# A change to a kernel

A Trainium2 kernel in raw Bass. Each change is traced through the code before it is run; then its result is given, and at the end why.

## The inputs

From the reference program:

~~~python
D_MODEL = 1024
BATCH = 1
SEQ = 512
DEPTH = 1
N_META = 16
GRID_W = 64
NA_WIN_ROWS = 8
NA_WIN_COLS = 16
NA_HEADS = 8
NA_HEAD_DIM = 64
NA_WIDTH = NA_HEADS * NA_HEAD_DIM
GLA_HEADS = 4
GLA_DK = 64
GLA_DV = 128
GLA_KW = GLA_HEADS * GLA_DK
GLA_VW = GLA_HEADS * GLA_DV
GLA_GATE_RANK = 16
GLA_GATE_TAU = 16.0
GLA_CHUNK = 64
MIX_WIDTH = NA_WIDTH + GLA_VW
IN_COLS = 3 * NA_WIDTH + 2 * GLA_KW + 2 * GLA_VW + 2 * GLA_GATE_RANK
D_FF = 2816
CONV_W = 3
RMS_EPS = 1e-6
HEAD_DIM = 64
ATTN_Q_HEADS = D_MODEL // (2 * HEAD_DIM)
ATTN_KV_HEADS = ATTN_Q_HEADS // 4
ATTN_GROUP = ATTN_Q_HEADS // ATTN_KV_HEADS
ATTN_WIDTH = ATTN_Q_HEADS * HEAD_DIM
KV_WIDTH = ATTN_KV_HEADS * HEAD_DIM
WINDOW = 128
BLOCK = 128
ROPE_THETA = 500000.0
ROT_DIM = HEAD_DIM // 4
RWKV_HEADS = D_MODEL // (2 * HEAD_DIM)
RWKV_WIDTH = RWKV_HEADS * HEAD_DIM
DECAY_RANK = 64
ICLR_RANK = 64
GATE_RANK = 128
N_BRANCH = 2
D_FF_2 = 4 * D_MODEL
PLE_DIM = 256
NORM_EPS = 1e-6
GN_EPS = 64e-5
O_Q = 0
def setup_inputs(seed=0):
    out = dict(first_inputs(seed))
    for name, value in second_inputs(seed + 1).items():
        if name != "x":
            out[name + "_2"] = value
    return out
def setup_inputs(seed=0):
    import zlib
    import numpy as np
    out = dict(_drawn_inputs(seed))
    spreads = {}
    factors = {'ffn_conv_b': 3.225,
     'norm_mix_2': 3.439,
     'q_norm_2': 8.0,
     'k_norm_2': 8.0,
     'sink_2': 8.0,
     'w2_2': 6.412,
     'k_k_2': 38.4,
     'k_a_2': 4.629,
     'lnx_w_2': 43.816,
     'lnx_b_2': 64.0,
     'norm_ple_2': 200.0,
     'norm_ffn_2': 8.0,
     'p_2': 6.623,
     'w_ple_gate_2': 8.0,
     'w_ple_2': 6.61}
    for name, (base, spread) in spreads.items():
        noise = np.random.default_rng([zlib.crc32(name.encode()), seed]).standard_normal(out[name].shape)
        drawn = base * np.exp(spread * noise) if base else spread * noise
        out[name] = __import__('jax').numpy.asarray(drawn.astype(out[name].dtype))
    for name, factor in factors.items():
        out[name] = (out[name] * factor).astype(out[name].dtype)
    return out
~~~

## The kernel

This version passes the check below. Parts that the changes do not touch are left out, as marked.

~~~python
import numpy as np
import concourse.bass as bass
from concourse import mybir
from contextlib import ExitStack
F32 = mybir.dt.float32
F32R = mybir.dt.float32r
U8 = mybir.dt.uint8
ALU = mybir.AluOpType
ACT = mybir.ActivationFunctionType
X = mybir.AxisListType.X
P = 128
D = 1024
KT = D // P
META = 16
GRID = 512
# ... lines 16 to 18 left out
SLOT = 256
# ... lines 20 to 31 left out
HD = 64
NB = GRID // P
WINDOW = 128
ROT = 8
RW_FI = 4
NCH = GRID // CH
GN_EPS = 64e-5
# ... lines 39 to 47 left out
N_PARAMS = _at
# ... lines 49 to 63 left out
def shape_constants():
# ... lines 65 to 67 left out
        table, to = (CONSTS, c) if name in CONSTS else (CONSTS2, c2)
# ... lines 69 to 97 left out
    for k in range(LEVELS):
        block = (p >> (k + 1)) == (f >> (k + 1))
        m[:, 0, k] = block & ((p >> k) % 2 == 1) & ((f >> k) % 2 == 0)
        m[:, 1, k] = block & ((p >> k) % 2 == 0) & ((f >> k) % 2 == 1)
# ... lines 102 to 105 left out
class Phase:
    def __init__(self, n0, c0, count, tiles, before):
        self.n0, self.c0, self.count, self.tiles, self.before = n0, c0, count, tiles, before
        self.more = False
    def done(self, j):
        return self.c0 + self.tiles * (j + 1)
    def end(self):
        return self.done(self.count - 1)
    def done_before(self, j):
        if past(j, 1):
# ... lines 116 to 127 stand in the diff
        self.tile_done = sem("tile_done")
        self.tile_free = sem("tile_free")
        self.phases = []
    def phase(self, count, tiles=2):
        before = self.phases[-1] if self.phases else None
        p = Phase(before.n0 + before.count if before else 0, before.end() if before else 0, count, tiles, before)
        if before:
            before.more = True
        self.phases.append(p)
        return p
def each_slot(eng, ph, body):
    def peeled(j):
        body(j, (ph.n0 + j) // 2, (ph.n0 + j) % 2)
    head = 2 + ph.n0 % 2
    pairs = (ph.count - head - 1) // 2
    if pairs < 2:
        for j in range(ph.count):
            peeled(j)
        return
    for j in range(head):
        peeled(j)
    with eng.Fori(0, pairs) as i:
        for r in range(2):
            body(head + 2 * i + r, (ph.n0 + head) // 2 + i, r)
    for j in range(head + 2 * pairs, ph.count):
        peeled(j)
def load_phase(sp, R, ph, src, size=KT * SLOT):
    def load(j, q, r):
        if past(ph.n0, 2) or past(j, 2 - ph.n0):
            sp.wait_ge(R.split, 2 * q + r - 1)
        sp.dma_start(R.raw[:, r, 0:size], src[bass.ds(j, 1), :, :].rearrange("o p n -> p (o n)")).then_inc(R.loaded[r], 16)
    each_slot(sp, ph, load)
def hi_slot(act, nc, R, q, r, free, size=KT * SLOT):
    act.wait_ge(R.loaded[r], 16 * q + 16)
    if free is not None:
        act.wait_ge(R.tile_done, free)
    nc.scalar.activation(R.hi[:, r, 0:size], R.raw[:, r, 0:size], ACT.Copy).then_inc(R.hi_done, 1)
# ... lines 165 to 168 left out
def lo_slot(dve, nc, R, q, r, size=KT * SLOT):
    dve.wait_ge(R.hi_done, 2 * q + r + 1)
    nc.vector.tensor_tensor(R.lo[:, r, 0:size], R.raw[:, r, 0:size], R.hi[:, r, 0:size].bitcast(F32),
                            ALU.subtract).then_inc(R.split, 1)
# ... lines 173 to 177 left out
    nc.tensor.matmul(out, w_hi, u_hi, start=start, stop=False)
    nc.tensor.matmul(out, w_lo, u_hi, start=False, stop=False)
    return nc.tensor.matmul(out, w_hi, u_lo, start=False, stop=stop)
# ... lines 181 to 190 left out
def gemm_slot(pe, nc, R, ph, j, q, r, u_hi, u_lo, outs, rows=range(KT), cols=SLOT, ready=None, then=None):
    pe.wait_ge(R.split, 2 * q + r + 1)
    for m in range(ph.tiles):
        place = (r * ph.tiles + m) % len(outs)
        t = ph.tiles * j + m
        if past(j, (len(outs) + ph.tiles - 1) // ph.tiles) or (isinstance(t, int) and t >= len(outs)):
            pe.wait_ge(R.tile_free, ph.c0 + t - len(outs) + 1)
        elif m == 0 and isinstance(j, int) and j == 0 and ph.c0:
            pe.wait_ge(R.tile_free, ph.c0)
        for part, (out, tok) in enumerate(outs[place]):
            for k, row in enumerate(rows):
                if ready and part == 0 and isinstance(t, int) and t == 0:
                    pe.wait_ge(ready[0], ready[1] + k + 1)
                at = k * cols + m * P
                last = three_pass(nc, out, R.hi[:, r, at:at + P], R.lo[:, r, at:at + P],
                                  u_hi[:, row, tok], u_lo[:, row, tok], k == 0, k == len(rows) - 1)
        last.then_inc(R.tile_done, 1)
        if then:
            then(m)
def norm_square(act, nc, x, sq, free, squared, tokens, loaded):
    for k in range(KT):
        if k % 2 == 0:
            act.wait_ge(loaded[k // 2], 16)
# ... lines 214 to 222 left out
def add_squares(pool, nc, sq, total, squared, added, n=0, count=KT - 1):
    for k in range(count):
        pool.wait_ge(squared, KT * n + k + 1)
        if k:
            pool.wait_ge(added, count * n + k)
            nc.gpsimd.tensor_tensor(total, total, sq[:, k % 2, :], ALU.add).then_inc(added, 1)
# ... lines 229 to 232 left out
        last = nc.tensor.matmul(out[0:n, j:j + 1], sq[:, n * j:n * j + n], C("ones")[:, 0:1], start=start and j == 0, stop=stop and j == groups - 1)
# ... lines 234 to 238 left out
        last = nc.tensor.matmul(out[:, c0:c0 + n], C("ones")[0:n, :], diag[0:n, j, :], start=True, stop=True)
    return last
def on_diagonal(dve, nc, C, diag, values, n, groups):
    return nc.vector.tensor_tensor(diag[0:n], C("ident")[0:n, 0:n].unsqueeze(1).broadcast_to([n, groups, n]),
                                   values.unsqueeze(2).broadcast_to([n, groups, n]), ALU.mult)
# ... lines 244 to 249 left out
def mixer_block(nc, io, C, PV, h, h_place, block, R, phases, u_hi, u_lo, acc):
    with ExitStack() as ctx:
        def sem(name):
            return nc.alloc_semaphore(f"m_{name}")
        def sb(name, shape, dt=F32):
            return ctx.enter_context(nc.sbuf_tensor(f"m_{name}", shape, dt))
# ... lines 256 to 280 left out
        bank = ctx.enter_context(nc.psum_tensor("m_bank", [P, 8, 512], F32))
# ... lines 282 to 289 left out
        T, TG = L // 6, 6
# ... lines 291 to 293 left out
        up = at_flat[0:33, 0:512]
# ... lines 295 to 330 left out
        up_loaded, ones_row, cleared = sem("up_loaded"), sem("ones_row"), sem("cleared")
# ... lines 332 to 441 left out
        def _(pe):
# ... lines 443 to 488 left out
            def raw(t):
# ... lines 490 to 1163 left out
def ffn_block(nc, io, C, PV, h, rms, block, R, into, out, groups, u_hi, u_lo, acc, before):
    with ExitStack() as ctx:
        def sem(name):
            return nc.alloc_semaphore(f"f_{name}")
        def sb(name, shape, dt=F32):
            return ctx.enter_context(nc.sbuf_tensor(f"f_{name}", shape, dt))
        def column(name, k=0):
            return PV[:, bass.ds(PARAMS[name][0] + k, 1)]
        places = [range(0, 8), [8, 0, 1, 2, 3, 4, 5, 6], [7, 0, 1, 2, 3, 4]]
        y_hi, y_lo = sb("y_hi", [P, 9, GRID], F32R), sb("y_lo", [P, 9, GRID], F32R)
        h_sq = sb("h_sq", [P, 2, L])
        T, TG = L // 6, 6
        diag = sb("diag", [P, TG, T])
        stat = sb("stat", [P, 2, TG])
# ... lines 1178 to 1180 left out
        bank = ctx.enter_context(nc.psum_tensor("f_bank", [P, 8, 512], F32))
# ... lines 1182 to 1188 left out
        outs = [[(bank[:, 2 * t + i, 0:part + 1], halves[i]) for i in range(2)] for t in range(4)]
# ... lines 1190 to 1199 left out
        psquared, scaled, added = (sem(x) for x in ("psquared", "scaled", "added"))
# ... lines 1201 to 1396 left out
def attention_block(nc, io, C, PV, h, zr, attn_t, rw_t, q_t, shift, small, c2, recurrent, gate_pre, rms, block, R, qkv, mixed, gates,
                    u_hi, u_lo, acc, cleared, before):
    with ExitStack() as ctx:
        def sem(name):
            return nc.alloc_semaphore(f"a_{name}")
        def sb(name, shape, dt=F32):
            return ctx.enter_context(nc.sbuf_tensor(f"a_{name}", shape, dt))
# ... lines 1404 to 1421 left out
        bank = ctx.enter_context(nc.psum_tensor("a_bank", [P, 8, 512], F32))
# ... lines 1423 to 1431 left out
        scaled, added, u_hi_done, u_done, x_squared, x_summed = (
            sem(x_) for x_ in ("scaled", "added", "u_hi_done", "u_done", "x_squared", "x_summed"))
# ... lines 1434 to 1455 left out
        R_, K_ = 0, RW_FI
# ... lines 1457 to 1497 left out
        def _(pe):
# ... lines 1499 to 1536 left out
            def products():
                for g in range(TILES):
# ... lines 1539 to 1542 left out
                    for k in range(KT):
                        at = k * SLOT + m * P
                        w_hi, w_lo = R.hi[:, r, at:at + P], R.lo[:, r, at:at + P]
# ... lines 1546 to 1563 left out
                    nc.tensor.transpose(bank[:, b, j * P:j * P + P], tok[:, t, j * P:j * P + P], C("ident"))
                nc.tensor.transpose(bank[:, b + 1, 0:P], tok[:, t, 512:640], C("ident")).then_inc(tq, 1)
# ... lines 1566 to 1590 left out
                    last = nc.tensor.transpose(bank[:, i % 2, c:c + P], s[:, i % 2, c:c + P], C("ident"))
# ... lines 1592 to 1605 left out
                    last = nc.tensor.transpose(bank[:, b, f * P:f * P + P], tok[:, t, f * P:f * P + P], C("ident"))
# ... lines 1607 to 1627 left out
                        last = nc.tensor.transpose(out[0:2 * RW_FI, t * P:t * P + P], w.length[:, at:at + 2 * RW_FI], C("ident"))
# ... lines 1629 to 1779 left out
        def _(dve):
# ... lines 1781 to 1832 left out
            def mixed_tile(g, split=True):
# ... lines 1834 to 1853 left out
                if g == 14:
# ... lines 1855 to 1861 left out
                    nc.vector.tensor_copy(w.selector.rearrange("p (a b) -> p a b", b=HD),
                                          C("ident")[0:2 * RW_FI, 0:2].unsqueeze(2).broadcast_to([2 * RW_FI, 2, HD])).then_inc(w.sem["sel_done"], 1)
# ... lines 1864 to 1871 left out
            def opening(i):
                if i == SUMS:
                    dve.wait_ge(w.sem["sg_done"], 1)
                    nc.vector.tensor_tensor_scan(w.cum, w.reset, w.sg, 0.0, ALU.mult, ALU.add).then_inc(w.sem["summed"], 1)
                    dve.wait_ge(w.sem["side_read"], 2)
                elif i == SUMS + 1:
                    dve.wait_ge(w.sem["summed"], 1)
                    nc.vector.tensor_tensor(w.before, w.cum, w.sg, ALU.subtract).then_inc(w.sem["c_done"], 1)
# ... lines 1880 to 1882 left out
                    nc.vector.reciprocal(w.length, w.length).then_inc(w.sem["krec"], 1)
                    nc.vector.tensor_scalar(w.kdir, w.rate, w.kah[:, 0:1], w.ka1[:, 0:1], ALU.mult, ALU.add).then_inc(w.sem["kd1"], 1)
# ... lines 1885 to 1889 left out
                elif i == LAST:
                    dve.wait_ge(w.sem["kk_done"], 1)
                    dve.wait_ge(w.sem["kd1"], 1)
                    nc.vector.tensor_tensor(w.kdir, w.kdir, zr[:, K_, :], ALU.mult).then_inc(w.sem["kd_done"], 1)
                    nc.vector.scalar_tensor_tensor(w.rate, w.rate, 1.0, rw_t[:, 0, :], ALU.add, ALU.mult).then_inc(w.sem["kd_done"], 1)
# ... lines 1895 to 1903 left out
            def copy_pt(i):
                c0 = keys(i // 8)[1]
                dve.wait_ge(p_done, i + 1)
                nc.vector.reciprocal(rden[:, i:i + 1], den[:, i:i + 1]).then_inc(r_done, 1)
# ... lines 1908 to 1911 left out
            for i in range(NI):
# ... lines 1913 to 1918 left out
                nc.vector.tensor_tensor(s[:, i % 2, c0:3 * P], bank[:, 4 + i % 2, c0:3 * P],
                                        const2("band")[:, b0:b0 + P * len(ks)], ALU.add).then_inc(s_read, 1)
                dve.wait_ge(s_read, i + 1)
                dve.wait_ge(s_sink, i + 1)
                nc.vector.tensor_reduce(nm[:, i % 2:i % 2 + 1], s[:, i % 2, c0:], X, ALU.max, negate=True).then_inc(mx_done, 1)
# ... lines 1924 to 1939 left out
class Pair:
    def __init__(self, first, second):
        self.parts = (first, second)
# ... lines 1943 to 1946 left out
class Recurrent:
# ... lines 1948 to 1955 left out
    def __init__(self, nc, zr, rw_t, acc, c2, scaled, shift, small, levels, masks):
        self.sem = {n: nc.alloc_semaphore(f"r_{n}") for n in self.NAMES}
        row = lambda k: acc[:, k, 0:GRID]
        self.zr, self.rw_t, self.scaled, self.levels, self.masks = zr, rw_t, scaled, levels, masks
        self.sg, self.rate, self.cum, self.before, self.e_neg, self.kdir = (row(k) for k in range(6))
        self.bz = acc[:, 6:8, 0:GRID]
        self.squares = (row(6), row(7), row(5), row(4))
        self.level_in = acc[:].rearrange("p a b -> p (a b)")[:, 2 * L:2 * L + 2 * LEVELS * CH]
        at, n = CONSTS2["scan"]
        self.reset = c2[:, at:at + n]
        self.lora = shift[:, :, 0:GRID]
        self.selector = small[0:2 * RW_FI, 0:P]
        self.length = small[:, P:P + 2 * RW_FI * NB]
        at = P + 2 * RW_FI * NB
        self.ka1, self.kah = small[:, at:at + RW_FI], small[:, at + RW_FI:at + 2 * RW_FI]
# ... lines 1971 to 1977 stand in the diff
            return ctx.enter_context(nc.sbuf_tensor(f"r_{name}", shape, dt))
        def column(name, k=0):
            at = PARAMS[name][0] + k
            return PV[:, at:at + 1]
        NU = 2 * RW_FI
        unit = lambda u: (u // 2, u % 2)
        KAPPA = float(np.exp(-0.5))
        zr, rw_t, levels, masks = w.zr, w.rw_t, w.levels, w.masks
        reset, lora, ka1, kah, half_w0, half_a0 = w.reset, w.lora, w.ka1, w.kah, w.half_w0, w.half_a0
        sg, rate, cum, before_sum, e_neg, kdir, bz = w.sg, w.rate, w.cum, w.before, w.e_neg, w.kdir, w.bz
        e_pos = cum
        lora_g = kdir
        r_s, a_s, b_s, k_s = (Pair(w.scaled[:, k, :], sb(n, [P, GRID])) for k, n in enumerate(("r_s", "a_s", "b_s", "k_s")))
# ... lines 1991 to 1999 left out
        stat = sb("stat", [P, 2, NB, 8])
        inverse_t, selector = sb("inverse_t", [2 * RW_FI, GRID]), sb("selector", [2 * RW_FI, GRID])
        bank = ctx.enter_context(nc.psum_tensor("r_bank", [P, 8, 512], F32))
# ... lines 2003 to 2011 left out
        step_done, step_add, state_done, y_done, y_sum, mean, centred, ysq, var, gstd, grs, yn, yt, scaled, gl_done, with_bonus, rw_done = (
            sem(n) for n in ("step_done", "step_add", "state_done", "y_done", "y_sum", "mean", "centred", "ysq", "var",
                             "gstd", "grs", "yn", "yt", "scaled", "gl_done", "with_bonus", "rw_done"))
        tiles = lambda a: a.rearrange("p (a b) -> p a b", a=NB)
# ... lines 2016 to 2032 left out
        R_, K_, V_ = 0, RW_FI, 2 * RW_FI
        lora_at = lambda u: 9 * u - 2 if u else 0
        turn_at = lambda u: 9 * u + 2
        keys_at = lambda u: 9 * u + (9 if u + 1 < NU else 7)
# ... lines 2037 to 2046 stand in the diff
                if n >= 2:
                    pe.wait_ge(side_read, n - 1)
                return bank[:, 6 + n % 2, :]
            def lora_products(u):
                fi, d = unit(u)
                nc.tensor.matmul(side(lora_at(u)), lora[0:64, d, fi * P:fi * P + P], zr[0:64, 12, :], start=True, stop=True).then_inc(side_done, 1)
                nc.tensor.matmul(side(lora_at(u) + 1), lora[64:128, d, fi * P:fi * P + P], zr[64:128, 12, :], start=True, stop=True).then_inc(side_done, 1)
# ... lines 2054 to 2066 left out
            def turn(u, first, last_one):
# ... lines 2068 to 2074 left out
                        last = nc.tensor.transpose(tile(out, t), tile(src, t), C("ident"))
                    last.then_inc(side_done, 1)
                if d == 1 and last_one == 3:
                    out = side(turn_at(u) + 4)
                    nc.tensor.matmul(out, C("head_ones"), bz[:, 0, :], start=True, stop=False)
                    nc.tensor.matmul(out, C("head_ones"), bz[:, 1, :], start=False, stop=True).then_inc(side_done, 1)
# ... lines 2081 to 2135 left out
            def keys_values(u):
                fi, d = unit(u)
                out = [side(keys_at(u)), side(keys_at(u) + 1)]
                block_products(lambda hh, half, t: out[hh][swap(hh, half), t * HD:t * HD + HD],
                               lambda hh, half, t: ak_t[hp(half), hh, t, :],
                               lambda hh, half, t: v_tm[hp(half), fi % 2, t, hh * HD:hh * HD + HD]).then_inc(side_done, 2)
# ... lines 2142 to 2195 left out
                last = nc.tensor.transpose(bank[0:2 * RW_FI, 0, t * P:t * P + P], w.length[:, 2 * RW_FI * t:2 * RW_FI * t + 2 * RW_FI], C("ident"))
# ... lines 2197 to 2228 left out
            for t in range(NB):
                if t >= 2:
                    pe.wait_ge(y_sum, 2 * (t - 1))
                for half in range(2):
# ... lines 2233 to 2235 left out
                    for fi in range(RW_FI):
                        for par in range(2):
                            for d, f in dirs:
                                last = nc.tensor.matmul(bank[hp(half), 2 + 2 * (t % 2) + par, fi * HD:fi * HD + HD],
                                                        zr[hp(par), (R_, K_)[d] + fi, tk], s[hp(par), f, 4 * d + fi, :],
                                                        start=(d, f) == dirs[0], stop=(d, f) == dirs[-1])
# ... lines 2242 to 2256 stand in the diff
                fi, d = unit(u)
                if u:
                    act.wait_ge(tt_done, 4 * u)
                n = lora_at(u)
                act.wait_ge(side_done, n + 1)
                nc.scalar.activation(sg[:], bank[:, 6 + n % 2, :], ACT.Tanh, scale=0.5, bias=half_w0[:, 4 * d + fi:4 * d + fi + 1]).then_inc(side_read, 1)
                act.wait_ge(side_done, n + 2)
                nc.scalar.activation(rate[:], bank[:, 7 - n % 2, :], ACT.Tanh, scale=0.5, bias=half_a0[:, 4 * d + fi:4 * d + fi + 1]).then_inc(side_read, 1)
                act.wait_ge(side_read, n + 1)
                nc.scalar.activation(sg[:], sg[:], ACT.Identity, scale=0.5, bias=0.5).then_inc(sg_done, 1)
# ... lines 2267 to 2304 left out
            nc.scalar.activation(inverse_t[:], bank[0:2 * RW_FI, 0, :], ACT.Copy).then_inc(inv_read, 1)
            for u in range(NU):
# ... lines 2307 to 2311 left out
                for dst in (x_t, x):
                    nc.scalar.activation(blocks(dst[:]), eight(mask("ident")), ACT.Copy).then_inc(x_init, 1)
                if u + 1 < NU:
                    rates(u + 1)
                for k in range(1, LEVELS):
# ... lines 2317 to 2320 left out
                    if k == 3 and u + 1 < NU:
                        decays(u + 1)
                    if k == NX and u + 1 < NU:
# ... lines 2324 to 2341 stand in the diff
            def sums(u):
                fi, d = unit(u)
                dve.wait_ge(sg_done, u + 1)
                if u:
                    dve.wait_ge(e_done, 3 * u)
                nc.vector.tensor_tensor_scan(cum[:], reset[:], sg[:], 0.0, ALU.mult, ALU.add).then_inc(summed, 1)
            def decay_sums(u):
# ... lines 2349 to 2352 left out
                else:
# ... lines 2354 to 2356 left out
                    nc.vector.tensor_tensor(cum[:], before_sum[:], sg[:], ALU.add).then_inc(c_done, 1)
            def directed_rate(u):
                fi, d = unit(u)
                dve.wait_ge(side_read, lora_at(u) + 2)
                nc.vector.tensor_scalar(kdir[:], rate[:], kah[:, fi:fi + 1], ka1[:, fi:fi + 1], ALU.mult, ALU.add).then_inc(kd1, 1)
            def directed(u):
# ... lines 2363 to 2365 left out
                nc.vector.tensor_tensor(kdir[:], kdir[:], zr[:, K_ + fi, :], ALU.mult).then_inc(kd_done, 1)
                nc.vector.scalar_tensor_tensor(rate[:], rate[:], 1.0, rw_t[:, fi, :], ALU.add, ALU.mult).then_inc(kd_done, 1)
            def scale_keys(u):
# ... lines 2369 to 2373 left out
                nc.vector.scalar_tensor_tensor(a_s[:, d, :], rw_t[:, fi, :], -1.0, before_sum[:], ALU.mult, ALU.mult).then_inc(tt_done, 1)
# ... lines 2375 to 2385 left out
            def scale_reads(u):
                fi, d = unit(u)
                nc.vector.tensor_tensor(r_s[:, d, :], zr[:, R_ + fi, :], e_pos[:], ALU.mult).then_inc(tt_done, 1)
            def bonus(u):
                fi, d = unit(u)
                dve.wait_ge(side_read, turn_at(u) + 5)
                nc.vector.tensor_tensor(rw_t[:, fi, :], bz[:, 0, :], zr[:, V_ + fi, :], ALU.mult).then_inc(bonus_done, 1)
# ... lines 2393 to 2413 left out
            def late(u):
# ... lines 2415 to 2419 left out
                nc.vector.tensor_tensor(by_half(zr[:, (R_, K_)[d] + fi, :]), two(0, 0), by_half(r_s[:, d, :]), ALU.add).then_inc(rp_read, 1)
                nc.vector.tensor_tensor(gi[:, :, 4 * d + fi, :].rearrange("p (t h) f -> p h t f", h=2), two(0, W), both(mask("ident")),
                                        ALU.add).then_inc(g_read, 1)
                dve.wait_ge(y0_done, u + 1)
                if d == 0:
                    dve.wait_ge(bonus_done, fi + 1)
                    nc.vector.tensor_copy(zr[:, V_ + fi, :], bank[:, 4, :]).then_inc(y0_read, 1)
                else:
                    dve.wait_ge(y0_read, u)
                    nc.vector.tensor_tensor(zr[:, V_ + fi, :], bank[:, 4, :], zr[:, V_ + fi, :], ALU.add).then_inc(y0_read, 1)
# ... lines 2430 to 2444 left out
            nc.vector.tensor_copy(selector[:].rearrange("p (a b) -> p a b", b=HD),
                                  C("ident")[0:2 * RW_FI, 0:2 * RW_FI].unsqueeze(2).broadcast_to([2 * RW_FI, 2 * RW_FI, HD])).then_inc(sel_done, 1)
# ... lines 2447 to 2476 left out
            for step in range(NCH - 1):
                for d in range(2):
# ... lines 2479 to 2481 left out
                    if step:
                        dve.wait_ge(step_done, 2 * (step - 1) + d + 1)
                        nc.vector.tensor_tensor(at, bank[:, d, 0:256].rearrange("p (a b) -> p a b", a=4), at, ALU.add).then_inc(step_add, 1)
                        dve.wait_ge(step_add, 2 * (step - 1) + d + 1)
                    nc.vector.tensor_tensor(at, at, pc[:, c, us].unsqueeze(2).broadcast_to([P, 4, HD]), ALU.mult).then_inc(state_done, 1)
            y = lambda t: zr[:, V_:V_ + RW_FI, t * P:t * P + P].rearrange("p a (b c) -> p a b c", b=2)
# ... lines 2488 to 2493 stand in the diff
                    src = bank[:, 2 + 2 * (t % 2) + par, 0:256].rearrange("p (a b) -> p a b", a=4)
                    nc.vector.tensor_tensor(y(t)[:, :, par, :], src, y(t)[:, :, par, :], ALU.add).then_inc(y_sum, 1)
                dve.wait_ge(y_sum, 2 * t + 2)
                nc.vector.tensor_reduce(per_head(0, t), y(t), X, ALU.add).then_inc(mean, 1)
                dve.wait_ge(mean, 2 * t + 1)
# ... lines 2499 to 2518 stand in the diff
        def sb(name, shape, dt=F32):
            return ctx.enter_context(nc.sbuf_tensor(f"g_{name}", shape, dt))
# ... lines 2521 to 2527 stand in the diff
        ff1, ff2 = [], []
        for _ in range(GROUPS):
            ff1.append(R.phase(4))
            ff2.append(R.phase(4))
        ple = R.phase(1, 8)
        pgate = R.phase(4)
# ... lines 2534 to 2541 stand in the diff
        sq_sum, rs, diag = rows[:, 0, :], rows[:, 1, :], rows[:, 2, :].rearrange("p (a b) -> p a b", a=NB)
        stat_t = sb("stat", [P, NB])
        stat = stat_t[:]
        bank = ctx.enter_context(nc.psum_tensor("g_bank", [P, 8, 512], F32))
        whole = slice(0, GRID)
        outs = [[(bank[:, b, :], whole)] for b in range(4)]
# ... lines 2548 to 2551 left out
        split_hi, split_lo, gate_open, both, m_hi, m_done = (
            sem(n) for n in ("split_hi", "split_lo", "gate_open", "both", "m_hi", "m_done"))
# ... lines 2554 to 2556 left out
        branches = (attn_t, rw_t)
        flat = lambda a, t: a[:, bass.ds(t, 1), :].rearrange("p o n -> p (o n)")
        block = ctx.enter_context(nc.Block())
        @block.sync
        def _(sp):
# ... lines 2562 to 2568 stand in the diff
            each_slot(sp, up, load_up)
            sp.dma_start(p_raw[:], io["p"]).then_inc(p_loaded, 16)
            load_phase(sp, R, out, io["w_out"])
# ... lines 2572 to 2580 left out
        @block.gpsimd
# ... lines 2582 to 2587 left out
        def _(pe):
# ... lines 2589 to 2596 left out
            def products(ph, hi, lo, rows=range(KT), cols=SLOT, ready=None, then=None):
                each_slot(pe, ph, lambda j, q, r: gemm_slot(pe, nc, R, ph, j, q, r, hi, lo, outs, rows, cols, ready,
# ... lines 2599 to 2602 left out
            def after_ple(j, m):
                if m == 3:
                    sums(2)
# ... lines 2606 to 2614 stand in the diff
                products(ff2[g], u_hi, u_lo, ready=(relu_done, KT * g))
            pe.wait_ge(p_done, 1)
            products(ple, p_hi, p_lo, range(2), D, then=after_ple)
            products(pgate, y_hi, y_lo, ready=(u_done, KT), then=after_gate)
        @block.scalar
        def _(act):
            def squares(n, ph):
                def tile(t):
                    act.wait_ge(R.tile_free, ph.c0 + t + 1)
                    nc.scalar.activation(y_hi[:, t, :], x[:, t, :], ACT.Copy, scale=gain(NORMS[n], t)).then_inc(u_hi_done, 1)
                    if t >= 2:
                        act.wait_ge(sq_added, (KT - 1) * (n - 1) + t - 1)
                    nc.scalar.activation(sq[:, t % 2, :], x[:, t, :], ACT.Square).then_inc(squared, 1)
# ... lines 2628 to 2632 left out
                each_slot(act, ph, slot)
                tile(KT - 2)
                tile(KT - 1)
            def norm(n):
                act.wait_ge(tok_sum, n)
                nc.scalar.activation(stat, bank[:, 4, 0:NB], ACT.Sqrt, scale=1.0 / D, bias=EPS).then_inc(tok_std, 1)
                act.wait_ge(row_done, n)
# ... lines 2640 to 2648 stand in the diff
                for t in range(4 * j, 4 * j + 4):
                    nc.scalar.activation(branch[:, t, :], branch[:, t, :], ACT.Sigmoid).then_inc(gate_open, 1)
                if j >= 2:
                    for t in range(4 * (j - 2), 4 * (j - 2) + 4):
                        act.wait_ge(both, t + 1)
                        nc.scalar.activation(u_hi[:, t, :], branch[:, t, :], ACT.Copy).then_inc(m_hi, 1)
            each_slot(act, up, up_slot)
            act.wait_ge(p_loaded, 16)
            nc.scalar.activation(p_hi[:], p_raw[:], ACT.Copy).then_inc(p_hi_done, 1)
# ... lines 2658 to 2681 left out
        def _(dve):
            def norm(n):
                dve.wait_ge(tok_std, n)
                nc.vector.reciprocal(stat, stat).then_inc(tok_rs, 1)
                dve.wait_ge(tok_rs, n)
                on_diagonal(dve, nc, C, diag, stat, P, NB).then_inc(tok_diag, 1)
            def add_to_x(ph, n=None):
                def low(t):
                    dve.wait_ge(u_hi_done, KT * (n - 1) + t + 1)
                    nc.vector.scalar_tensor_tensor(y_lo[:, t, :], x[:, t, :], gain(NORMS[n], t), y_hi[:, t, :].bitcast(F32),
                                                   ALU.mult, ALU.subtract).then_inc(u_done, 1)
                def slot(j, q, r):
                    lo_next(dve, nc, R, ph, j, q, r)
                    for m in range(2):
                        t = 2 * j + m
                        dve.wait_ge(R.tile_done, ph.c0 + t + 1)
                        nc.vector.tensor_tensor(x[:, t, :], bank[:, (2 * r + m) % 4, :], x[:, t, :], ALU.add).then_inc(R.tile_free, 1)
                        if n and t:
                            low(t - 1)
                each_slot(dve, ph, slot)
# ... lines 2702 to 2711 stand in the diff
                    t = 4 * j + m
                    dve.wait_ge(R.tile_done, up.c0 + t + 1)
                    dve.wait_ge(gate_open, t + 1)
                    nc.vector.tensor_tensor(branch[:, t, :], bank[:, m, :], branch[:, t, :], ALU.mult).then_inc(R.tile_free, 1)
                if j >= 2:
                    for t in range(4 * (j - 2), 4 * (j - 2) + 4):
                        dve.wait_ge(R.tile_free, up.c0 + KT + t + 1)
                        nc.vector.tensor_tensor(branch[:, t, :], branch[:, t, :], branch[:, KT + t, :], ALU.add).then_inc(both, 1)
                    for t in range(4 * (j - 2), 4 * (j - 2) + 4):
                        dve.wait_ge(m_hi, t + 1)
                        nc.vector.tensor_tensor(u_lo[:, t, :], branch[:, t, :], u_hi[:, t, :].bitcast(F32), ALU.subtract).then_inc(m_done, 1)
            each_slot(dve, up, up_slot)
            dve.wait_ge(p_hi_done, 1)
            nc.vector.tensor_tensor(p_lo[:], p_raw[:], p_hi[:].bitcast(F32), ALU.subtract).then_inc(p_done, 1)
# ... lines 2726 to 2756 left out
            def pgate_slot(j, q, r):
                lo_next(dve, nc, R, pgate, j, q, r)
                for m in range(2):
# ... lines 2760 to 2765 left out
                    nc.vector.tensor_tensor(x[:, t, :], branch[:, t, :], x[:, t, :], ALU.add).then_inc(x_done, 1)
            each_slot(dve, pgate, pgate_slot)
class Consts:
    def __init__(self, t):
        self.all = t
# ... lines 2771 to 2773 left out
def two_layers(nc, io):
    with ExitStack() as ctx:
        C = Consts(ctx.enter_context(nc.sbuf_tensor("consts", [P, N_CONSTS], F32)))
        PV = ctx.enter_context(nc.sbuf_tensor("params", [P, N_PARAMS], F32))
        h_place = -(-nc.sbuf_base // 32) * 32
# ... lines 2779 to 2784 stand in the diff
        with ExitStack() as all_stages:
            acc = late.enter_context(nc.sbuf_tensor("acc", [P, KT, L], F32))
            block = all_stages.enter_context(nc.Block())
            with ExitStack() as shared:
                R = Ring(shared, nc, "w")
                mixer = [R.phase(count, tiles) for count, tiles in ((1, 1), (2, 2), (4, 5), (4, 2), (2, 5), (2, 4), (2, 4))]
# ... lines 2791 to 2796 left out
                u_hi, u_lo = (shared.enter_context(nc.sbuf_tensor(n, [P, KT, L], F32R)) for n in ("u_hi", "u_lo"))
                cleared = nc.alloc_semaphore("cleared")
                first = nc.snapshot_sems()
                after_mixer = mixer_block(nc, io, C, PV, h, h_place, block, R, mixer, u_hi, u_lo, acc)
                after_ffn = ffn_block(nc, io, C, PV, h, rms, block, R, into, out, groups, u_hi, u_lo, acc, after_mixer)
                spent = nc.allocated_since(first)
                attn_t, rw_t = (ctx.enter_context(nc.sbuf_tensor(n, [P, 4, GRID], F32, side="right")) for n in ("attn_t", "rw_t"))
                zr = right("zr", [P, 14, GRID])
                q_t, shift = right("q_t", [P, 4, GRID]), right("shift", [P, 2, GRID + 2])
                small, c2 = right("small", [P, 10 * HD]), right("consts2", [P, N_CONSTS2])
                levels, masks = right("levels", [P, 2, LEVELS, NB * CH // 2], U8), right("masks", [P, len(CHUNK_MASKS), CH])
                def recurrent():
                    @block.gpsimd
                    def _(pool):
                        pool.wait_ge(R.tile_done, mixed.c0 + 2)
                        pool.wait_ge(R.tile_free, mixed.c0 + 2)
                        pool.wait_ge(R.split, mixed.n0 + 2)
                        nc.clear_and_free_semaphores(spent)
                        pool.sem_inc(cleared, 1)
# ... lines 2816 to 2826 stand in the diff
    r, n = w.shape
    assert r == rows * P and n % cols == 0
    return np.ascontiguousarray(w.reshape(rows, P, n // cols, cols).transpose(2, 1, 0, 3).reshape(n // cols, P, rows * cols))
def _columns(*vectors):
    return np.concatenate([np.asarray(v).reshape(-1, P).T for v in vectors], axis=1)
def pack(inputs):
# ... lines 2833 to 2837 left out
    z = np.pad(w[:, 3072:3104], ((0, 0), (0, SLOT - 32)))
# ... lines 2839 to 2847 left out
    up = np.zeros((33, 512), np.float32)
# ... lines 2849 to 2881 left out
    arrays, io = {}, {}
    for name, value in pack(inputs).items():
        arrays[f"in_{name}"] = value
        io[name] = nc.dram_tensor(f"in_{name}", value.shape, _mybir.dt.from_np(value.dtype), kind="ExternalInput").ap()
# ... lines 2886 to 2890 left out
~~~

## The check

Each version is built for the chip and then run in the instruction-level simulator with its race detector on. The run must end, and the outputs must be finite and agree with the reference within bounds. A version can fail by a data race, a semaphore race, a deadlock, NaN or inf, wrong values, a read of memory that it has not written, or a refusal by the build. The simulator fills memory that was never written with NaN and refuses most reads of bytes that still belong to an earlier tile. The race detector takes semaphore waits and drains, with what follows from them, as order. Queue order serves between TensorE's matmuls and transposes, except in the row-tile case below; on another engine it does not order a compute instruction's write after an earlier compute instruction's read, whatever the distance. It also counts as data races, when nothing orders them, two engines on one PSUM bank and 32-partition quadrant, reads included; two matmuls from different row tiles of one tiling mode into one bank and quadrant; and two Pool instructions in which different Q7 cores both read or both write the same 16 partitions, the cores being counted from each operand's start partition. A wait on an engine's compute instruction covers its earlier compute instructions. Most reads of SBUF or PSUM bytes last written under another tensor's name are refused, padding included.

## Change 1, to the kernel above

~~~diff
--- before.py
+++ after.py
@@ -116,12 +116,14 @@
             return self.done(j - 1)
         return self.before.end() if self.before else None
 class Ring:
-    def __init__(self, ctx, nc, tag):
+    def __init__(self, ctx, nc, tag, raw=True):
         def sem(name):
             return nc.alloc_semaphore(f"{tag}_{name}")
         def sb(name, dt):
             return ctx.enter_context(nc.sbuf_tensor(f"{tag}_{name}", [P, 2, KT * SLOT], dt))
-        self.raw, self.hi, self.lo = sb("w_raw", F32), sb("w_hi", F32R), sb("w_lo", F32R)
+        if raw:
+            self.raw = sb("w_raw", F32)
+        self.hi, self.lo = sb("w_hi", F32R), sb("w_lo", F32R)
         self.loaded = [sem("w_loaded0"), sem("w_loaded1")]
         self.hi_done = sem("w_hi_done")
         self.split = sem("w_split")
@@ -1971,7 +1973,7 @@
         at += 2 * RW_FI
         self.pc = small[:, at + 4 * RW_FI:at + 4 * RW_FI + 16 * RW_FI].rearrange("p (a b) -> p a b", b=2 * RW_FI)
         self.half_w0, self.half_a0 = small[:, at:at + 2 * RW_FI], small[:, at + 2 * RW_FI:at + 4 * RW_FI]
-def rwkv_block(nc, io, C, PV, w, block, before):
+def rwkv_block(nc, io, C, PV, w, early, block, before):
     with ExitStack() as ctx:
         sem = w.sem.get
         def sb(name, shape, dt=F32):
@@ -2037,10 +2039,15 @@
         W = NB * CH
         NX = LEVELS - 1
         tiles_free, last_tile, scores_done, out_turned, out_read, gate_stored, last_gate = before
+        up_loaded = nc.alloc_semaphore("r_up_loaded")
+        turned_bank = (6, 7, 0, 1)
         @block.sync
         def _(sp):
             sp.wait_ge(tt_done, 4 * NU)
             sp.dma_start(lora_g, io["lora_g"]).then_inc(gate_loaded, 16)
+            for r in range(2):
+                sp.dma_start(early[:, r, :], io["w_up"][r, :, :]).then_inc(up_loaded, 16)
+            sp.wait_ge(up_loaded, 32)
         @block.tensor
         def _(pe):
             def side(n):
@@ -2242,15 +2249,15 @@
                 last.then_inc(y_done, 1)
             pe.wait_ge(gate_sig, 1)
             pe.wait_ge(gate_loaded, 16)
-            pe.wait_ge(yn, NB)
-            for fi in range(RW_FI):
-                if fi >= 2:
-                    pe.wait_ge(scaled, fi - 1)
-                    pe.wait_ge(rw_done, fi - 1)
-                for t in range(NB):
-                    last = nc.tensor.transpose(tile(bank[:, 6 + fi % 2, :], t), tile(zr[:, V_ + fi, :], t), C("ident"))
+            for t in range(NB):
+                pe.wait_ge(yn, t + 1)
+                for fi in range(RW_FI):
+                    last = nc.tensor.transpose(tile(bank[:, turned_bank[fi], :], t), tile(zr[:, V_ + fi, :], t), C("ident"))
                 last.then_inc(yt, 1)
-                nc.tensor.matmul(bank[:, fi % 2, :], lora_g[:, fi * P:fi * P + P], zr[:, 13, :], start=True, stop=True).then_inc(gl_done, 1)
+                if t < 2:
+                    pe.wait_ge(y_sum, 6 + 2 * t)
+                    for fi in (2 * t, 2 * t + 1):
+                        nc.tensor.matmul(bank[:, 2 + fi, :], lora_g[:, fi * P:fi * P + P], zr[:, 13, :], start=True, stop=True).then_inc(gl_done, 1)
         @block.scalar
         def _(act):
             def rates(u):
@@ -2324,18 +2331,23 @@
                         keys_token_major(u + 1)
                         token_major(u + 1, 0, 2)
                 late(u)
+            nc.scalar.activation(stat[:, 1, 0, 0:1], C("ones")[:, 0:1], ACT.Sqrt)
+            def root(t):
+                act.wait_ge(var, t + 1)
+                nc.scalar.activation(stat[:, 1, t, :], stat[:, 1, t, :], ACT.Sqrt, scale=1.0 / HD, bias=GN_EPS).then_inc(gstd, 1)
             for t in range(NB):
                 act.wait_ge(centred, t + 1)
                 if t >= 2:
                     act.wait_ge(var, t - 1)
                 nc.scalar.activation(tiles(bz[:, t % 2, :]), zr[:, V_:V_ + RW_FI, t * P:t * P + P], ACT.Square).then_inc(ysq, 1)
-            act.wait_ge(var, NB)
-            nc.scalar.activation(stat[:, 1], stat[:, 1], ACT.Sqrt, scale=1.0 / HD, bias=GN_EPS).then_inc(gstd, 1)
+                if t >= 1:
+                    root(t - 1)
+            root(NB - 1)
+            act.wait_ge(yt, NB)
             for fi in range(RW_FI):
-                act.wait_ge(yt, fi + 1)
                 if fi >= 2:
                     act.wait_ge(rw_done, fi - 1)
-                nc.scalar.activation(bz[:, fi % 2, :], bank[:, 6 + fi % 2, :], ACT.Identity, scale=column("lnx_w", fi),
+                nc.scalar.activation(bz[:, fi % 2, :], bank[:, turned_bank[fi], :], ACT.Identity, scale=column("lnx_w", fi),
                                      bias=column("lnx_b", fi)).then_inc(scaled, 1)
         @block.vector
         def _(dve):
@@ -2488,6 +2500,14 @@
             per_head = lambda k, t: stat[:, k, t, :].rearrange("p (a b) -> p a b", a=4)
             over_head = lambda k, t: per_head(k, t).unsqueeze(3).broadcast_to([P, 4, 2, HD])
             dve.wait_ge(y0_read, NU)
+            def variance(t):
+                dve.wait_ge(ysq, t + 1)
+                nc.vector.tensor_reduce(per_head(1, t), tiles(bz[:, t % 2, :]).rearrange("p a (b c) -> p a b c", b=2), X, ALU.add).then_inc(var, 1)
+            def normalised(t):
+                dve.wait_ge(gstd, t + 1)
+                nc.vector.reciprocal(stat[:, 1, t, :], stat[:, 1, t, :]).then_inc(grs, 1)
+                dve.wait_ge(grs, t + 1)
+                nc.vector.tensor_tensor(y(t), y(t), over_head(1, t), ALU.mult).then_inc(yn, 1)
             for t in range(NB):
                 dve.wait_ge(y_done, t + 1)
                 for par in range(2):
@@ -2499,20 +2519,20 @@
                 nc.vector.tensor_scalar(stat[:, 0, t, :], stat[:, 0, t, :], 1.0 / HD, None, ALU.mult).then_inc(mean, 1)
                 dve.wait_ge(mean, 2 * t + 2)
                 nc.vector.tensor_tensor(y(t), y(t), over_head(0, t), ALU.subtract).then_inc(centred, 1)
-                dve.wait_ge(ysq, t + 1)
-                nc.vector.tensor_reduce(per_head(1, t), tiles(bz[:, t % 2, :]).rearrange("p a (b c) -> p a b c", b=2), X, ALU.add).then_inc(var, 1)
-            dve.wait_ge(gstd, 1)
-            nc.vector.reciprocal(stat[:, 1], stat[:, 1]).then_inc(grs, 1)
-            dve.wait_ge(grs, 1)
-            for t in range(NB):
-                nc.vector.tensor_tensor(y(t), y(t), over_head(1, t), ALU.mult).then_inc(yn, 1)
+                if t >= 2:
+                    normalised(t - 2)
+                if t >= 1:
+                    variance(t - 1)
+            normalised(NB - 2)
+            variance(NB - 1)
+            normalised(NB - 1)
             for fi in range(RW_FI):
                 dve.wait_ge(scaled, fi + 1)
                 nc.vector.tensor_tensor(bz[:, fi % 2, :], bz[:, fi % 2, :], rw_t[:, fi, :], ALU.add).then_inc(with_bonus, 1)
                 dve.wait_ge(with_bonus, fi + 1)
                 dve.wait_ge(gl_done, fi + 1)
-                nc.vector.tensor_tensor(rw_t[:, fi, :], bank[:, fi % 2, :], bz[:, fi % 2, :], ALU.mult).then_inc(rw_done, 1)
-def merge_block(nc, io, C, PV, h, attn_t, rw_t, gate_pre):
+                nc.vector.tensor_tensor(rw_t[:, fi, :], bank[:, 2 + fi, :], bz[:, fi % 2, :], ALU.mult).then_inc(rw_done, 1)
+def merge_block(nc, io, C, PV, h, attn_t, rw_t, gate_pre, early_place):
     with ExitStack() as ctx:
         def sem(name):
             return nc.alloc_semaphore(f"g_{name}")
@@ -2521,7 +2541,7 @@
         def gain(name, k=0):
             at = PARAMS[name][0] + k
             return PV[:, at:at + 1]
-        R = Ring(ctx, nc, "g")
+        R = Ring(ctx, nc, "g", False)
         GROUPS = D_FF2 // D
         up = R.phase(4, 4)
         out = R.phase(4)
@@ -2534,8 +2554,10 @@
         x = h[:, :, META:L]
         u_hi, u_lo = sb("u_hi", [P, KT, GRID], F32R), sb("u_lo", [P, KT, GRID], F32R)
         y_hi, y_lo = sb("y_hi", [P, KT, GRID], F32R), sb("y_lo", [P, KT, GRID], F32R)
+        p_raw = sb("p_raw", [P, 2, GRID])
+        assert -(-nc.sbuf_base // 32) * 32 == early_place
+        R.raw = sb("w_raw", [P, 2, KT * SLOT])
         branch = sb("branch", [P, 2 * KT, GRID])
-        p_raw = sb("p_raw", [P, 2, GRID])
         p_hi, p_lo = sb("p_hi", [P, 2, GRID], F32R), sb("p_lo", [P, 2, GRID], F32R)
         sq = branch[:, 8:10, :]
         rows = sb("rows", [P, 3, GRID])
@@ -2562,7 +2584,9 @@
             def load_up(j, q, r):
                 if j >= 2:
                     sp.wait_ge(R.split, j - 1)
-                sp.dma_start(R.raw[:, r, :], io["w_up"][j, :, :]).then_inc(R.loaded[r], 16)
+                    sp.dma_start(R.raw[:, r, :], io["w_up"][j, :, :]).then_inc(R.loaded[r], 16)
+                else:
+                    sp.sem_inc(R.loaded[r], 16)
                 if j == 1:
                     for k in range(4):
                         sp.dma_start(branch[:, 4 * k:4 * k + 4, :], gate_pre[:, 4 * k:4 * k + 4, :]).then_inc(gate_loaded[k], 16)
@@ -2606,9 +2630,10 @@
             def after_gate(j, m):
                 if j == 0 and m == 0:
                     spread(2)
-            pe.wait_ge(split_lo, 2)
-            each_slot(pe, up, lambda j, q, r: gemm_slot(pe, nc, R, up, j, q, r, y_hi, y_lo, outs,
-                                                       range(4 * (j // 2), 4 * (j // 2) + 4), 512))
+            def up_slot(j, q, r):
+                pe.wait_ge(split_lo, 1 + j // 2)
+                gemm_slot(pe, nc, R, up, j, q, r, y_hi, y_lo, outs, range(4 * (j // 2), 4 * (j // 2) + 4), 512)
+            each_slot(pe, up, up_slot)
             products(out, u_hi, u_lo, ready=(m_done, 0))
             for g in range(GROUPS):
                 products(ff1[g], y_hi, y_lo, ready=(u_done, 0) if g == 0 else None, then=after_first if g == 0 else None)
@@ -2640,9 +2665,9 @@
                 nc.scalar.activation(rs, bank[:, 5, :], ACT.Copy).then_inc(row_read, 1)
             def weights(ph):
                 each_slot(act, ph, lambda j, q, r: hi_next(act, nc, R, ph, j, q, r))
-            for b in range(2):
-                nc.scalar.activation(y_hi[:, 4 * b:4 * b + 4, :], branches[b][:], ACT.Copy).then_inc(split_hi, 1)
+            nc.scalar.activation(y_hi[:, 0:4, :], branches[0][:], ACT.Copy).then_inc(split_hi, 1)
             hi_slot(act, nc, R, 0, 0, None)
+            nc.scalar.activation(y_hi[:, 4:8, :], branches[1][:], ACT.Copy).then_inc(split_hi, 1)
             def up_slot(j, q, r):
                 hi_next(act, nc, R, up, j, q, r)
                 act.wait_ge(gate_loaded[j], 16)
@@ -2702,10 +2727,11 @@
                 if n:
                     low(KT - 1)
             for b in range(2):
+                if b:
+                    lo_slot(dve, nc, R, 0, 0)
                 dve.wait_ge(split_hi, b + 1)
                 nc.vector.tensor_tensor(y_lo[:, 4 * b:4 * b + 4, :], branches[b][:], y_hi[:, 4 * b:4 * b + 4, :].bitcast(F32),
                                         ALU.subtract).then_inc(split_lo, 1)
-            lo_slot(dve, nc, R, 0, 0)
             def up_slot(j, q, r):
                 lo_next(dve, nc, R, up, j, q, r)
                 for m in range(4):
@@ -2779,6 +2805,7 @@
         h = ctx.enter_context(nc.sbuf_tensor("h", [P, KT, L], F32))
         rms = ctx.enter_context(nc.sbuf_tensor("rms", [P, L], F32))
         gate_pre = nc.dram_tensor("gate_pre", (P, 2 * KT, GRID), F32).ap()
+        early_place = -(-nc.sbuf_base // 32) * 32 + 4 * (4 * KT * SLOT + 4 * KT * GRID + 2 * GRID)
         late = ExitStack()
         before = nc.snapshot_sems()
         right = lambda n, shape, dt=F32: late.enter_context(nc.sbuf_tensor(n, shape, dt, side="right"))
@@ -2816,11 +2843,12 @@
                     return Recurrent(nc, zr, rw_t, acc, c2, q_t, shift, small, levels, masks)
                 after = attention_block(nc, io, C, PV, h, zr, attn_t, rw_t, q_t, shift, small, c2, recurrent, gate_pre, rms, block, R,
                                         qkv, mixed, gates, u_hi, u_lo, acc, cleared, after_ffn)
-            rwkv_block(nc, io, C, PV, after[0], block, after[1:])
+            early = nc.alloc_sbuf_tensor_at("early", [P, 2, KT * SLOT], F32, offset=early_place)
+            rwkv_block(nc, io, C, PV, after[0], early, block, after[1:])
         nc.clear_and_free_semaphores(nc.allocated_since(before))
         nc.all_engine_barrier()
         late.close()
-        merge_block(nc, io, C, PV, h, attn_t, rw_t, gate_pre)
+        merge_block(nc, io, C, PV, h, attn_t, rw_t, gate_pre, early_place)
 def _feature_major(a):
     return np.ascontiguousarray(a.reshape(a.shape[0], -1, P).transpose(2, 1, 0))
 def _slots(w, rows=KT, cols=SLOT):
~~~

### Trace

1. Hunks in order.
- `Ring` gets `raw=True`; with False no `w_raw` is allocated.
- `rwkv_block` takes `early`. SP adds two DMAs into `early` on `up_loaded`, and `turned_bank = (6, 7, 0, 1)` is defined.
- The PE tail loops over tiles; gate products go to banks 2 to 5.
- ACT adds a warm-up Sqrt, and `root(t)` is per tile.
- DVE pipelines `variance` and `normalised`; the final read moves to `bank[:, 2 + fi, :]`.
- Merge builds its ring without raw, moves `p_raw` up, asserts an address, then allocates `R.raw`.
- `load_up` increments `R.loaded[r]` instead of loading for j < 2.
- PE `up_slot` waits on `split_lo` per half; the ACT and DVE splits interleave with slot 0.
- `two_layers` computes `early_place` and allocates `early` there.

2. Ring and addresses. The offset is 4 * (4*2048 + 4*8*512 + 1024) = 4 * (8192 + 16384 + 1024) = 102400 bytes above the aligned base. Merge allocates hi and lo (32768 bytes), four of u/y (65536) and `p_raw` (4096), which is also 102400. So `g_w_raw` starts exactly at `early_place`, as the assert demands. The size matches as well: both are [P, 2, 2048] fp32, 16384 bytes.

3. SP in the recurrent block. Two DMAs increment `up_loaded` by 16 each, and `sp.wait_ge(up_loaded, 32)` waits for the total only, so the Trainium skill's warning on intermediate counts of a shared DMA semaphore does not bite. Whether rwkv's own tensors reach 102400 bytes above the base depends on left-out allocations, so no fault is claimed there.

4. PE tail, banks. Could a transpose into banks 6, 7, 0, 1 meet an older reader? The first waits for `yn` 1. That follows DVE's whole recurrence on banks 0 and 1, and through `gstd` 1 it follows ACT's earlier side reads. For the gate products, y tiles use `2 + 2 * (t % 2) + par`: t = 0 and 2 use banks 2, 3; t = 1 and 3 use banks 4, 5. At t = 0 the wait is `y_sum` 6, after DVE read tile 2, and fi = 0, 1 write banks 2, 3. At t = 1 the wait is 8, after tile 3, and fi = 2, 3 write banks 4, 5. DVE may still read 4, 5 while PE writes 2, 3, which are different banks. This closes by counts.

5. ACT and DVE pipeline, four trips.
- DVE t = 0 gives `centred` 1; t = 1 gives `centred` 2, then `variance(0)` needs `ysq` 1 and gives `var` 1.
- ACT t = 0 squares; t = 1 squares, then `root(0)` needs `var` 1 and gives `gstd` 1.
- DVE t = 2 gives `centred` 3, then `normalised(0)` needs `gstd` 1, then `variance(1)` needs `ysq` 2.
- ACT t = 2 needs `centred` 3 and `var` 1 before it overwrites bz slot 0; `root(1)` needs `var` 2.
- DVE t = 3 gives `centred` 4, `normalised(1)`, `variance(2)`. ACT t = 3 needs `var` 2; `root(2)` needs `var` 3.
- The last DVE calls are `normalised(2)` on `gstd` 3, `variance(3)` on `ysq` 4, `normalised(3)` on `gstd` 4; `root(3)` needs `var` 4.

No cycle appears. The warm-up Sqrt writes `stat[:, 1, 0, 0:1]` and is overwritten by `variance(0)`, which waits for a later ACT instruction, `ysq` 1.

6. Final products. ACT waits `yt` 4, so all transposes are complete. Its bz writes follow `variance(3)` through `var`, `gstd`, `yn` and `yt`. DVE then reads banks 2 to 5 while ACT reads 6, 7, 0, 1, with `gl_done` fi + 1 waited for. The removed PE waits on `scaled` and `rw_done` guarded bank reuse, and each of the eight banks is now written once, so they are not missed.

7. Merge splits. `up` has count 4 and n0 0; `pairs` is (4 - 2 - 1) // 2 = 0, so every j is a plain integer. ACT issues split 0, hi slot 0, split 1. DVE issues lo of branch 0, `lo_slot`, which needs `hi_done` 1, then lo of branch 1. PE j = 0, 1 reads rows 0 to 3 after `split_lo` 1; j = 2, 3 reads rows 4 to 7 after `split_lo` 2. Correct and free of cycles.

8. `load_up` counts. For j = 0, 1, `sp.sem_inc(R.loaded[r], 16)` satisfies `act.wait_ge(R.loaded[r], 16 * q + 16)` with q = 0. For j = 2 the DMA follows `R.split` 1 and brings `loaded[0]` to 32. The values are ordered and never ambiguous. The bytes themselves were landed before `nc.all_engine_barrier()`, because SP waited for 32.

9. Under which name were those bytes written? The only writer of slots 0 and 1 before their first use is `sp.dma_start(early[:, r, :], io["w_up"][r, :, :])`, into the tensor named "early". The first reader is `hi_slot(act, nc, R, 0, 0, None)`, that is `nc.scalar.activation(R.hi[:, r, 0:size], R.raw[:, r, 0:size], ACT.Copy)`. There `R.raw = sb("w_raw", [P, 2, KT * SLOT])`, and merge's `sb` names it `g_w_raw`. No instruction in merge writes `R.raw` for j = 0 or 1: the `else` branch only increments. So the read takes bytes last written under another tensor's name, which the check refuses even at an equal address and with equal data.

10. Does anything rename or rewrite them? `R.raw` is not bound to `early`, merge receives only `early_place`, and the assert compares addresses, not names. `lo_slot` reads the same bytes under `g_w_raw`. Nothing printed closes this.

11. Weighing. The synchronisation, bank and value paths close. The aliased read occurs on every schedule, at the first weight slot of merge. The omitted allocations and the behaviour of `alloc_sbuf_tensor_at` leave some doubt, but the forecast is a refused read of another tensor's data.

Verdict before the run: it reads memory that it has not written, or goes out of bounds (chance of passing: 14 in 100).

### Result

The version read memory that it had not written, or went out of bounds.

~~~text
RuntimeError: Attempt to read data for sbuf tensor g_w_raw (id: 86) accessed memory that's potentially conflicting with
  - early_11132 (line 2846, 
~~~

## Trying a fix

Step 9 found this: `g_w_raw` (id 86) is `R.raw` as merge's first slots read it, and `early_11132`, whose entry gives line 2846, holds the bytes; the message is cut there. Merge must use `early` itself, with its place still reserved.

~~~diff
--- before.py
+++ after.py
@@ -2533,5 +2533,5 @@
                 dve.wait_ge(gl_done, fi + 1)
                 nc.vector.tensor_tensor(rw_t[:, fi, :], bank[:, 2 + fi, :], bz[:, fi % 2, :], ALU.mult).then_inc(rw_done, 1)
-def merge_block(nc, io, C, PV, h, attn_t, rw_t, gate_pre, early_place):
+def merge_block(nc, io, C, PV, h, attn_t, rw_t, gate_pre, early, early_place):
     with ExitStack() as ctx:
         def sem(name):
@@ -2557,5 +2557,6 @@
         p_raw = sb("p_raw", [P, 2, GRID])
         assert -(-nc.sbuf_base // 32) * 32 == early_place
-        R.raw = sb("w_raw", [P, 2, KT * SLOT])
+        sb("w_raw", [P, 2, KT * SLOT])
+        R.raw = early
         branch = sb("branch", [P, 2 * KT, GRID])
         p_hi, p_lo = sb("p_hi", [P, 2, GRID], F32R), sb("p_lo", [P, 2, GRID], F32R)
@@ -2849,5 +2850,5 @@
         nc.all_engine_barrier()
         late.close()
-        merge_block(nc, io, C, PV, h, attn_t, rw_t, gate_pre, early_place)
+        merge_block(nc, io, C, PV, h, attn_t, rw_t, gate_pre, early, early_place)
 def _feature_major(a):
     return np.ascontiguousarray(a.reshape(a.shape[0], -1, P).transpose(2, 1, 0))
~~~

Slots 0 and 1, and every later ring load and read, now go through the name `early`. The unused `w_raw` allocation keeps `branch` and the rest off its 16384 bytes per partition, so addresses and space are unchanged. The run had already reached merge, so earlier reads were accepted. What remains is a fault behind the first one, such as a race in left-out merge lines, or a handle that outlives its block; both seem unlikely. Chance of passing: 85 in 100.

The patched version passed the check.

The run confirms that sharing the name `early` satisfies the check; the patched version was not run on a chip. Addresses, data and order stay as they were, so the patch only quiets the check. It gives up no part of the prefetch. "Merge must use `early` itself" is too strong: a DMA into `g_w_raw` before the first read would also serve, at the price of the prefetch.

## Why change 1 failed

The deciding rule is the check's own: most reads of SBUF or PSUM bytes last written under another tensor's name are refused, `hi_slot`'s here among them. Before the change, `load_up` wrote slots 0 and 1 through `R.raw`, the tensor that `hi_slot` read.

By the printed code this read would do no harm on a chip (not run): SP waits for the full `up_loaded` 32, which the Trainium skill's DMA page takes as landed data, and `nc.all_engine_barrier()` follows.

The trace in hindsight. The forecast was right, and by the real cause. Step 9 decided it, and step 10 added that the assert compares addresses only. The result settles the doubt in step 11 about `alloc_sbuf_tensor_at`: the tensor keeps its own identity. Step 3 left open whether rwkv's tensors reach `early`; that rested on left-out lines. The patched version keeps that placement and those DMAs and passed, so in the simulator no overlap there breaks the check; whether the tensors overlap at all still rests on left-out lines.

To carry over. When bytes are written through one tensor and read at the same address through another, check the name at the read as well as the address and the semaphore; an address assert does not pass the bytes on to the new name.
